# A change to a kernel

A Trainium2 kernel in Tile. Each change is traced through the code before it is run; then its result is given, and at the end why.

## The inputs

From the reference program:

~~~python
D_MODEL = 2048
BATCH = 1
SEQ = 256
DEPTH = 2
HEAD_DIM = 64
MIX_WIDTH = D_MODEL
RW_WIDTH = MIX_WIDTH // 2
AT_WIDTH = MIX_WIDTH - RW_WIDTH
RW_HEADS = RW_WIDTH // HEAD_DIM
AT_HEADS = AT_WIDTH // HEAD_DIM
GQA_GROUP = 4
AT_KV_HEADS = AT_HEADS // GQA_GROUP
KV_WIDTH = AT_KV_HEADS * HEAD_DIM
DECAY_RANK = max(32, int(round(1.8 * D_MODEL ** 0.5 / 32)) * 32)
ICLR_RANK = DECAY_RANK
WINDOW = 128
BLOCK = 128
ROPE_THETA = 10000.0
NORM_EPS = 1e-6
LNX_EPS = 64e-5
RW_SHIFT_WIDTH = 3 * RW_WIDTH + DECAY_RANK + ICLR_RANK
IN_COLS = RW_SHIFT_WIDTH + RW_WIDTH + AT_WIDTH + 2 * KV_WIDTH + AT_WIDTH
kernel_name = "hybrid_rwkv7_swa_sink_encoder"
_drawn_inputs = setup_inputs
def setup_inputs(seed: int = 0) -> dict:
    key = jax.random.key(seed)
    ks = jax.random.split(key, 18)
    f32 = jnp.float32
    nrm = lambda k, shape, s: jax.random.normal(k, shape, f32) * s
    x = nrm(ks[0], (BATCH, SEQ, D_MODEL), 1.0)
    positions = (jnp.arange(SEQ, dtype=jnp.int32)[None, :]
                 + jax.random.randint(ks[1], (BATCH, 1), 0, 1024, dtype=jnp.int32))
    norm_g = 1.0 + nrm(ks[2], (DEPTH, D_MODEL), 0.02)
    w_in = nrm(ks[3], (DEPTH, D_MODEL, IN_COLS), D_MODEL ** -0.5)
    shift_mu = jax.random.uniform(ks[4], (DEPTH, 2, RW_SHIFT_WIDTH), f32, 0.0, 0.5)
    profile = jnp.tile(-6.5 + 5.0 * jnp.linspace(0.0, 1.0, HEAD_DIM, dtype=f32) ** 0.85, RW_HEADS)
    w0 = profile + nrm(ks[5], (DEPTH, 2, RW_WIDTH), 0.1)
    decay_up = nrm(ks[6], (DEPTH, 2, DECAY_RANK, RW_WIDTH), 0.5 * DECAY_RANK ** -0.5)
    a0 = nrm(ks[7], (DEPTH, 2, RW_WIDTH), 0.1)
    iclr_up = nrm(ks[8], (DEPTH, 2, ICLR_RANK, RW_WIDTH), 0.5 * ICLR_RANK ** -0.5)
    k_k = 0.85 + nrm(ks[9], (DEPTH, RW_WIDTH), 0.02)
    k_a = 1.0 + nrm(ks[10], (DEPTH, RW_WIDTH), 0.02)
    r_k = nrm(ks[11], (DEPTH, RW_HEADS, HEAD_DIM), 0.1)
    lnx_g = 1.0 + nrm(ks[12], (DEPTH, RW_WIDTH), 0.02)
    lnx_b = nrm(ks[13], (DEPTH, RW_WIDTH), 0.02)
    sink = nrm(ks[14], (DEPTH, AT_HEADS), 0.5)
    w_out = nrm(ks[15], (DEPTH, MIX_WIDTH, D_MODEL), MIX_WIDTH ** -0.5)
    final_g = 1.0 + nrm(ks[16], (D_MODEL,), 0.02)
    return {"x": x, "positions": positions, "norm_g": norm_g, "w_in": w_in, "shift_mu": shift_mu,
            "w0": w0, "decay_up": decay_up, "a0": a0, "iclr_up": iclr_up, "k_k": k_k, "k_a": k_a,
            "r_k": r_k, "lnx_g": lnx_g, "lnx_b": lnx_b, "sink": sink, "w_out": w_out,
            "final_g": final_g}
def setup_inputs(seed=0):
    import zlib
    import numpy as np
    out = dict(_drawn_inputs(seed))
    spreads = {}
    factors = {'decay_up': 4.253,
     'k_k': 5.065,
     'k_a': 4.067,
     'lnx_g': 4.904,
     'lnx_b': 4.629,
     'sink': 8.0,
     'final_g': 2.905}
    for name, (base, spread) in spreads.items():
        noise = np.random.default_rng([zlib.crc32(name.encode()), seed]).standard_normal(out[name].shape)
        drawn = base * np.exp(spread * noise) if base else spread * noise
        out[name] = jnp.asarray(drawn.astype(out[name].dtype))
    for name, factor in factors.items():
        out[name] = (out[name] * factor).astype(out[name].dtype)
    return out
~~~

## The kernel

This version passes the check below. Parts that the changes do not touch are left out, as marked.

~~~python
from contextlib import ExitStack
import numpy as np
import concourse.bass as bass
import concourse.tile as tile
from concourse import mybir
from concourse._compat import with_exitstack
F32 = mybir.dt.float32
F32R = mybir.dt.float32r
F16 = mybir.dt.float16
U8 = mybir.dt.uint8
I32 = mybir.dt.int32
AF = mybir.ActivationFunctionType
ALU = mybir.AluOpType
AX = mybir.AxisListType
PSUM = bass.MemoryType.PSUM
D = 2048
T = 256
DEPTH = 2
RW = 1024
NKT = D // 128
NP = 8
RANK = 96
NORM_EPS = 1e-6
LNX_EPS = 64e-5
CHUNK = 64
NC = T // CHUNK
DECAY_C = -0.5 * float(np.exp(-0.5))
NEG = -1e30
P_NG, P_MU0, P_MU1, P_KK, P_KA, P_RK, P_LG, P_LB, P_A0 = 0, 16, 42, 68, 76, 84, 92, 100, 108
P_N = 124
NSH = 26
def _layout():
    names = ["ident", "ones", "bones", "bones2", "cen", "trif", "trib", "gmf", "gmb"]
    off = {n: 128 * i for i, n in enumerate(names)}
    n = 128 * len(names)
    off["band"] = n
    n += 512
    off["inv"] = n
    off["sgn"] = n + 1
    n += 2
    off["lvl"] = n
    n += 64 * len(LEVELS)
    off["eye"] = n
    return off, n + 64
MAGIC = 12582912.0
PI_IN = 3.1415925
def split_const(v, bits, n):
    parts = []
    rest = float(v)
    for i in range(n):
        q = 2.0 ** (int(np.floor(np.log2(abs(rest)))) - bits + 1)
        p = np.round(rest / q) * q if i < n - 1 else float(np.float32(rest))
        parts.append(float(p))
        rest -= p
    return parts
LEVELS = [1, 2, 4, 8, 16, 32]
C_OFF, C_N = _layout()
C_KEEP = C_OFF["lvl"]
# ... lines 59 to 95 left out
def hybrid_trunk_kernel(ctx, tc, xT, wi, wv, wo, par, fing, dup, iup, sink, pos, cst, out):
    nc = tc.nc
    V, A, G, PE, SY = nc.vector, nc.scalar, nc.gpsimd, nc.tensor, nc.sync
    def pool(name, bufs, **kw):
        return ctx.enter_context(tc.tile_pool(name=name, bufs=bufs, **kw))
    ctx.enter_context(tc.manual_schedule(engines={mybir.EngineType.PE}))
    cp = pool("cp", 1)
    wrp = pool("wrp", 3)
    wsp = pool("wsp", 2)
    sp = pool("sp", 1)
    big = pool("big", 4)
    dram = pool("dram", 1, space=bass.MemoryType.DRAM)
    ps_main = pool("ps_main", 3, space=PSUM)
    ps_c = pool("ps_c", 1, space=PSUM)
    ps_w = pool("ps_w", 3, space=PSUM)
    def wbank(name):
        return ps_w.tile([128, 512], F32, tag="w", name=name)
    def st(tag, shape, dt=F32, bufs=1):
        return sp.tile([128, *shape], dt, tag=tag, name=tag, bufs=bufs)
    half = (slice(0, 64), slice(64, 128))
    NL = len(LEVELS)
    PR = cp.tile([128, DEPTH, P_N], F32, name="PR")
    C = cp.tile([128, C_KEEP], F32, name="C")
    cc = lambda n, w=128: C[:, C_OFF[n] : C_OFF[n] + w]
    ident, ones, bones, bones2, cen = (cc(n) for n in ("ident", "ones", "bones", "bones2", "cen"))
# ... lines 121 to 123 left out
    def bigt(dt, name):
        return big.tile([128, NKT, T], dt, tag="big", name=name)
    def x_square(ACC, x, k):
        if k == 0:
            A.activation(ACC, x, AF.Square)
        else:
            sq = st("mf", [T])
            A.activation(sq, x, AF.Square)
            V.tensor_tensor(ACC, ACC, sq, op=ALU.add)
    def x_split(XH, XL, x, k, l):
        g = PR[:, l, P_NG + k : P_NG + k + 1]
        A.activation(XH[:, k, :], x, AF.Copy, scale=g)
        V.scalar_tensor_tensor(XL[:, k, :], x, g, XH[:, k, :].bitcast(F32), op0=ALU.mult, op1=ALU.subtract)
    def rms(ACC):
        pr = wbank("pr")
        for b in range(2):
            PE.matmul(pr[:, b : b + 1], ACC[:, b * 128 : (b + 1) * 128], ones[:, 0:1], start=True, stop=True)
        rt = st("rt", [2])
        V.tensor_scalar(rt, pr[:, 0:2], 1.0 / D, NORM_EPS, op0=ALU.mult, op1=ALU.add)
        G.tensor_tensor(rt, rt, mhalf[:, 0:2], op=ALU.pow)
        dg = st("dg", [2, 128])
        pb = wbank("pb")
        for b in range(2):
            V.tensor_scalar(dg[:, b, :], ident, rt[:, b : b + 1], None, op0=ALU.mult)
            PE.matmul(pb[:, b * 128 : (b + 1) * 128], ones, dg[:, b, :], start=True, stop=True)
        rb = st("rb", [T])
        A.activation(rb, pb[:, 0:T], AF.Copy)
        return rt, rb
    def wload(src):
        raw = wrp.tile([128, 1024], F32, tag="raw", name="raw")
        SY.dma_start(out=raw, in_=src)
        return raw
    def wsplit(raw):
        hi = wsp.tile([128, 1024], F32R, tag="hi", name="hi")
        lo = wsp.tile([128, 1024], F32R, tag="lo", name="lo")
        A.activation(hi, raw, AF.Copy)
        V.tensor_tensor(lo, raw, hi.bitcast(F32), op=ALU.subtract)
        return hi, lo
    def halves(src, first=None):
        return [lambda: wsplit(first if first is not None else wload(src[0])), lambda: wsplit(wload(src[1]))]
    class Stream:
        def __init__(self):
            self.q = []
            self.ready = None
        def add(self, load, steps, done=None):
            self.q.append((load, steps, done))
        def left(self):
            return sum(len(x[1]) for x in self.q)
        def run(self, n=None):
            n = self.left() if n is None else n
            while n > 0 and self.q:
                load, steps, done = self.q[0]
                w = self.ready if self.ready is not None else load()
                self.ready = None
                if not isinstance(w, list):
                    w = [w]
                if len(w) == 1:
                    w.append(self.q[1][0]() if len(self.q) > 1 else None)
                while steps and n > 0:
                    steps.pop(0)(w[0])
                    n -= 1
                if steps:
                    self.ready = w
                else:
                    self.q.pop(0)
                    self.ready = w[1]
                    if done:
                        done()
    S = Stream()
    def gemm(src, rh, rl, evac, first=None, begin=None):
        box = []
        def step(kk):
            def f(w):
                if not box:
                    box.append(ps_main.tile([128, T], F32, tag="m", name="pm"))
                    if begin:
                        begin()
                pm = box[0]
                k = kk % 8
                wh, wl = w[0][:, k * 128 : (k + 1) * 128], w[1][:, k * 128 : (k + 1) * 128]
                PE.matmul(pm, wh, rh[:, kk, :], start=(kk == 0), stop=False)
                PE.matmul(pm, wh, rl[:, kk, :], start=False, stop=False)
                PE.matmul(pm, wl, rh[:, kk, :], start=False, stop=(kk == 15))
            return f
        ld = halves(src, first)
        S.add(ld[0], [step(k) for k in range(8)])
        S.add(ld[1], [step(k) for k in range(8, 16)], lambda: evac(box[0]))
    first_w = wload(wi[0, 0, 0])
    XH, XL = bigt(F32R, "XH"), bigt(F32R, "XL")
    ACC = st("acc", [T])
    SY.dma_start(out=PR, in_=par.rearrange("l p n -> p l n"))
    xs = []
    for k in range(NKT):
        x = st("x", [T], bufs=3)
        SY.dma_start(out=x, in_=xT[:, k, :])
        x_split(XH, XL, x, k, 0)
        x_square(ACC, x, k)
    SY.dma_start(out=C, in_=cst[:, 0:C_KEEP])
    mhalf = cp.tile([128, 4], F32, name="mhalf")
    V.memset(mhalf, -0.5)
    DP = cp.tile([128, DEPTH, NSH + 8 + 8 + 16], F32, name="DP")
    LV = cp.tile([128, NL, 512], U8, name="LV")
    EYE = cp.tile([128, 64], F16, name="EYE")
    FG = cp.tile([128, NKT], F32, name="FG")
    SK = cp.tile([128, DEPTH * 16], F32, name="SK")
    COS = cp.tile([128, T], F32, name="COS")
    SIN = cp.tile([128, T], F32, name="SIN")
    def setup():
        posi = st("t1", [T], I32, bufs=3)
        SY.dma_start(out=posi, in_=pos.to_broadcast([128, T]))
        SY.dma_start(out=FG, in_=fing)
        SY.dma_start(out=SK, in_=sink.to_broadcast([128, DEPTH * 16]))
        cin = st("mv", [C_N - C_KEEP], bufs=2)
        SY.dma_start(out=cin, in_=cst[:, C_KEEP:C_N])
        for l in range(DEPTH):
            s = DP[:, l, 0:NSH]
            V.tensor_tensor(s, PR[:, l, P_MU0 : P_MU0 + NSH], PR[:, l, P_MU1 : P_MU1 + NSH], op=ALU.add)
            V.tensor_scalar(s, s, -1.0, 1.0, op0=ALU.mult, op1=ALU.add)
            h = DP[:, l, NSH : NSH + 8]
            V.tensor_scalar(h, PR[:, l, P_KA : P_KA + 8], 0.5, None, op0=ALU.mult)
            V.tensor_scalar(DP[:, l, NSH + 8 : NSH + 16], h, -1.0, 1.0, op0=ALU.mult, op1=ALU.add)
            V.tensor_scalar(DP[:, l, NSH + 16 : NSH + 32], PR[:, l, P_A0 : P_A0 + 16], 0.5, None, op0=ALU.mult)
        V.tensor_scalar(SK, SK, 8.0, None, op0=ALU.mult)
        yield
        ang = st("g", [T], bufs=2)
        nn = st("g", [T], bufs=2)
        V.tensor_copy(ang, posi)
        V.tensor_scalar(ang, ang, C[:, C_OFF["inv"] : C_OFF["inv"] + 1], None, op0=ALU.mult)
        def reduce_by(dst, src, period, bits, shift):
            V.tensor_scalar(nn, src, 1.0 / period, shift, op0=ALU.mult, op1=ALU.add)
            V.tensor_scalar(nn, nn, MAGIC, MAGIC, op0=ALU.add, op1=ALU.subtract)
            cur = src
            for p in split_const(period, bits, 4):
                V.scalar_tensor_tensor(dst, nn, -p, cur, op0=ALU.mult, op1=ALU.add)
                cur = dst
        two_pi = 2.0 * np.pi
        reduce_by(ang, ang, two_pi * 4096.0, 7, 0.0)
        for dst, shift, add in ((SIN, 0.0, 0.0), (COS, 0.25, np.pi / 2)):
            reduce_by(dst, ang, two_pi, 11, shift)
            if add:
                V.tensor_scalar(dst, dst, float(add), None, op0=ALU.add)
            V.tensor_scalar(dst, dst, PI_IN, -PI_IN, op0=ALU.min, op1=ALU.max)
            A.activation(dst, dst, AF.Sin)
        V.tensor_scalar(SIN, SIN, C[:, C_OFF["sgn"] : C_OFF["sgn"] + 1], None, op0=ALU.mult)
        yield
        V.tensor_copy(
            LV.rearrange("p l (n x) -> p l n x", x=32),
            cin[:, 0 : 64 * NL].rearrange("p (l s x) -> p l s x", s=2, x=32)[:, :, 0, :].unsqueeze(2).to_broadcast([128, NL, 16, 32]),
        )
        V.tensor_copy(
            LV.rearrange("p l (n x) -> p l n x", x=32)[:, :, 8:16, :],
            cin[:, 0 : 64 * NL].rearrange("p (l s x) -> p l s x", s=2, x=32)[:, :, 1, :].unsqueeze(2).to_broadcast([128, NL, 8, 32]),
        )
        V.tensor_copy(EYE, cin[:, 64 * NL : 64 * NL + 64])
        yield
    def window(n, *gens):
        gens = [[iter(g), m, 0] for g, m in gens]
        groups = max([m for _, m, _ in gens], default=1)
        done = 0
        for i in range(groups):
            for e in gens:
                while e[2] * groups < (i + 1) * e[1]:
                    next(e[0], None)
                    e[2] += 1
            upto = n * (i + 1) // groups
            S.run(upto - done)
            done = upto
        for e in gens:
            for _ in e[0]:
                pass
    xin = xT
    for l in range(DEPTH):
        prm = lambda o, j: PR[:, l, o + j : o + j + 1]
        dpm = lambda o, j: DP[:, l, o + j : o + j + 1]
        rt, rb = rms(ACC)
        MH, ML = bigt(F32R, "MH"), bigt(F32R, "ML")
        ct = [0]
        def inproj(evac, first=None):
            s = wi[l, ct[0]]
            ct[0] += 1
            gemm(s, XH, XL, evac, first)
        def shift_evac(j, dst):
            def evac(pm):
                u = st("u", [T], bufs=2)
                V.tensor_tensor(u, pm, rb, op=ALU.mult)
                A.activation(dst, u, AF.Identity, scale=dpm(0, j))
                V.scalar_tensor_tensor(dst[:, 1:T], u[:, 0 : T - 1], prm(P_MU0, j), dst[:, 1:T], op0=ALU.mult, op1=ALU.add)
                V.scalar_tensor_tensor(dst[:, 0 : T - 1], u[:, 1:T], prm(P_MU1, j), dst[:, 0 : T - 1], op0=ALU.mult, op1=ALU.add)
            return evac
        def silu_evac(dst):
            def evac(pm):
                g = st("g", [T], bufs=2)
                th = st("g", [T], bufs=2)
                V.tensor_tensor(g, pm, rb, op=ALU.mult)
                A.activation(th, g, AF.Tanh, scale=0.5)
                V.scalar_tensor_tensor(dst, th, 1.0, g, op0=ALU.add, op1=ALU.mult)
            return evac
        def mix_split(j, y, g2):
            mf = st("mf", [T])
            V.scalar_tensor_tensor(mf, y, 0.5, g2, op0=ALU.mult, op1=ALU.mult)
            A.activation(MH[:, j, :], mf, AF.Copy)
            V.tensor_tensor(ML[:, j, :], mf, MH[:, j, :].bitcast(F32), op=ALU.subtract)
        TW = st("TW", [T])
        XA = st("XA", [T])
        xw = st("r", [T], bufs=3)
        def xw_evac(pm):
            shift_evac(24, xw)(pm)
            A.activation(TW[0:RANK, :], xw[0:RANK, :], AF.Tanh)
            V.memset(TW[RANK : RANK + 1, :], 1.0)
        inproj(xw_evac, first_w if l == 0 else None)
        inproj(shift_evac(25, XA))
        def pair_gemms(p, t):
            for n, b in (("k", 2), ("v", 3), ("r", 3), ("gr", 3)):
                t[n] = st(n, [T], bufs=b)
            iu = t["iu"] = st("iu", [2, 128], bufs=2)
            SY.dma_start(out=iu[0:RANK], in_=iup[l, :, :, p * 128 : (p + 1) * 128].rearrange("d r c -> r d c"))
            du = t["du"] = st("du", [2, 128], bufs=2)
            SY.dma_start(out=du[0 : RANK + 1], in_=dup[l, :, :, p * 128 : (p + 1) * 128].rearrange("d r c -> r d c"))
            inproj(shift_evac(p, t["k"]))
            inproj(shift_evac(8 + p, t["v"]))
            inproj(shift_evac(16 + p, t["r"]))
            inproj(silu_evac(t["gr"]))
        def scan_a(p, t):
            K, VV, R, iu, du = t["k"], t["v"], t["r"], t["iu"], t["du"]
            dd = lambda x: x.rearrange("p (d x) -> p d x", d=2)
            two = lambda x: x.unsqueeze(1).to_broadcast([128, 2, T])
            c8 = lambda x: x.rearrange("p (n j) -> p n j", j=64)
            pz = wbank("pz")
            for d in range(2):
                for b in range(2):
                    PE.matmul(pz[:, (2 * d + b) * 128 : (2 * d + b + 1) * 128], TW[0 : RANK + 1, b * 128 : (b + 1) * 128], du[0 : RANK + 1, d, :], start=True, stop=True)
            LW = st("lw", [2, 2, 128])
            lwf = LW.rearrange("p d b x -> p (d b x)")
            A.activation(lwf, pz, AF.Tanh, scale=0.5)
            V.tensor_scalar(lwf, lwf, 1.0, None, op0=ALU.add)
            pa = wbank("pa")
            for d in range(2):
                PE.matmul(pa[:, d * T : (d + 1) * T], iu[0:RANK, d, :], XA[0:RANK, :], start=True, stop=True)
            TH = st("th", [2 * T])
            for d in range(2):
                A.activation(TH[:, d * T : (d + 1) * T], pa[:, d * T : (d + 1) * T], AF.Tanh, scale=0.5, bias=dpm(NSH + 16, d * 8 + p))
            sq = st("t1", [T], bufs=3)
            A.activation(sq, K, AF.Square, scale=prm(P_KK, p))
            KR = st("kr", [T])
            A.activation(KR, K, AF.Identity, scale=prm(P_KK, p))
            yield
            pk = wbank("pk")
            PE.matmul(pk[:, 0:T], bones2, sq, start=True, stop=True)
            pl = wbank("pl")
            for d in range(2):
                for b in range(2):
                    PE.matmul(pl[:, d * 256 + b * 128 : d * 256 + (b + 1) * 128], LW[:, d, b, :], tri[d], start=True, stop=True)
            PP = st("pp", [2, NC, 64])
            IP = st("ip", [2, NC, 64])
            A.activation(PP.rearrange("p d c j -> p (d c j)"), pl, AF.Exp)
            A.activation(IP.rearrange("p d c j -> p (d c j)"), pl, AF.Exp, scale=-1.0)
            KD = st("kd", [T])
            V.reciprocal(KD, pk[:, 0:T])
            V.scalar_tensor_tensor(KD, KD, 0.5e24, KR, op0=ALU.min, op1=ALU.mult)
            yield
            MV = st("mv", [2, NC, 2, 64], bufs=2)
            BK = st("bk", [2, NC, 3, 64])
            km = st("km", [2 * T])
            kr4 = KR.rearrange("p (c j) -> p c j", j=64)
            V.scalar_tensor_tensor(MV[:, 0, :, 0, 1:64], PP[:, 0, :, 0:63], -1.0, kr4[:, :, 1:64], op0=ALU.mult, op1=ALU.mult)
            V.scalar_tensor_tensor(MV[:, 1, :, 0, 0:63], PP[:, 1, :, 1:64], -1.0, kr4[:, :, 0:63], op0=ALU.mult, op1=ALU.mult)
            A.activation(MV[:, 0, :, 0, 0:1], kr4[:, :, 0:1], AF.Copy, scale=-1.0)
            A.activation(MV[:, 1, :, 0, 63:64], kr4[:, :, 63:64], AF.Copy, scale=-1.0)
            A.activation(km, TH, AF.Identity, scale=dpm(NSH, p), bias=dpm(NSH + 8, p))
            V.scalar_tensor_tensor(dd(TH), dd(TH), 1.0, two(KD), op0=ALU.add, op1=ALU.mult)
            BK8 = BK.rearrange("p d c s j -> p (d c) s j")
            IP8 = IP.rearrange("p d c j -> p (d c) j")
            V.tensor_tensor(BK8[:, :, 1, :], c8(TH), IP8, op=ALU.mult)
            V.tensor_tensor(dd(km), dd(km), two(K), op=ALU.mult)
            V.tensor_tensor(BK8[:, :, 2, :], c8(km), IP8, op=ALU.mult)
            A.activation(BK8[64:128, :, 0, :], BK8[64:128, :, 2, :], AF.Copy)
            V.tensor_tensor(
                MV[:, :, :, 1, :], R.rearrange("p (c j) -> p c j", j=64).unsqueeze(1).to_broadcast([128, 2, NC, 64]), PP, op=ALU.mult
            )
            PC = st("pc", [2, NC], bufs=2)
            A.activation(PC[:, 0, :], PP[:, 0, :, 63], AF.Copy)
            A.activation(PC[:, 1, :], PP[:, 1, :, 0], AF.Copy)
            yield
            GE = [st(f"ge{h}", [2, NC, 2, 64], bufs=2) for h in range(2)]
            AT = st("at", [2, NC, 64], F16)
            for d in range(2):
                for h in range(2):
                    pg = wbank("pg")
                    for c in range(NC):
                        PE.matmul(
                            pg[:, c * 128 : (c + 1) * 128],
# ... lines 415 to 418 left out
                    V.tensor_tensor(
                        GE[h][:, d].rearrange("p c s j -> p c (s j)"),
                        pg.rearrange("p (c x) -> p c x", c=NC),
                        gm[d].unsqueeze(1).to_broadcast([128, NC, 128]),
                        op=ALU.mult,
                    )
                yield
            for h in range(2):
                A.activation(AT[half[h]].rearrange("p d c j -> p (d c) j"), GE[h][half[h]].rearrange("p d c s j -> p (d c) s j")[:, :, 0, :], AF.Copy)
            TV = st("tv", [2, 2, NC * 64], F16)
            V.tensor_copy(TV.rearrange("p s d (c j) -> p (s d c) j", j=64), EYE.unsqueeze(1).to_broadcast([128, 16, 64]))
            yield
            hb = [(d, c, h) for d in range(2) for c in range(NC) for h in range(2)]
            Tm = lambda d: TV[:, d, d]
            Vm = lambda d: TV[:, 1 - d, d]
            for li, b in enumerate(LEVELS):
                sub = lambda x, o: x.rearrange("p (n two b) -> p n two b", two=2, b=b)[:, :, o, :]
                blk = lambda x: x.rearrange("p (n b) -> p n b", b=b)
                mk = [blk(LV[:, li, s * 256 : (s + 1) * 256]) for s in range(2)]
                pq = wbank("pq")
# ... lines 439 to 449 left out
                Q = st("q16", [2, NC * 64], F16)
# ... lines 451 to 470 left out
            FN = st("q16", [2, NC * 64], F16)
# ... lines 472 to 477 left out
            VF = st("vf", [2, NC * 64])
            for d in range(2):
                V.scalar_tensor_tensor(VF[:, d], Vm(d), 2.0, pn[:, d * T : (d + 1) * T], op0=ALU.mult, op1=ALU.add)
            for h in range(2):
                for d in range(2):
                    c3 = slice(1, 4) if d == 0 else slice(0, 3)
                    A.activation(GE[h][half[h], d, c3, 0, :], MV[half[h], d, c3, 0, :], AF.Copy)
            BT = st("bt", [2, 2, 3, 64])
            for h in range(2):
                pt = wbank("pt")
                for d in range(2):
                    for i in range(3):
                        PE.transpose(
                            pt[:, (d * 3 + i) * 64 : (d * 3 + i + 1) * 64],
                            BK[half[h], d, order[d][i], 1 - h : 3 - h, :].rearrange("p s j -> p (s j)"),
                            ident[half[h], half[h]],
                        )
                A.activation(BT[:, h].rearrange("p d i j -> p (d i j)"), pt[:, 0:384], AF.Copy)
            yield
            SUV = st("suv", [2, NC, 2, 64])
            pv = wbank("pv")
            for b in range(2):
                PE.matmul(pv[:, b * 128 : (b + 1) * 128], VV[:, b * 128 : (b + 1) * 128], cen, start=True, stop=True)
            for h in range(2):
                for q in range(2):
                    dst = SUV[half[1 - h], :, :, h, :].rearrange("p d (b q) j -> p d b q j", q=2)[:, :, :, q, :]
                    src = pv[half[q], 0:T].rearrange("p (b x) -> p b x", b=2)[:, :, h * 64 : h * 64 + 64]
                    for d in range(2):
                        if q:
                            A.activation(dst[:, d], src, AF.Copy)
                        else:
                            V.tensor_copy(dst[:, d], src)
            V.tensor_tensor(km[:, 0:T], km[:, 0:T], km[:, T : 2 * T], op=ALU.add)
            V.scalar_tensor_tensor(km[:, 0:T], km[:, 0:T], prm(P_RK, p), R, op0=ALU.mult, op1=ALU.mult)
            pb = wbank("pbn")
            PE.matmul(pb[:, 0:T], bones, km[:, 0:T], start=True, stop=True)
            bv = st("bv", [T], bufs=2)
            V.tensor_tensor(bv, pb[:, 0:T], VV, op=ALU.mult)
            t.update(GE=GE, MV=MV, VF=VF, BT=BT, SUV=SUV, PC=PC, bv=bv)
            yield
        order = (list(range(NC)), list(range(NC - 1, -1, -1)))
        cs = lambda c: slice(c * 64, (c + 1) * 64)
        def scan_b(p, t):
            GE, MV, VF, BT, SUV, PC, bv = (t[n] for n in ("GE", "MV", "VF", "BT", "SUV", "PC", "bv"))
            py = ps_c.tile([128, NC, 64], F32, tag="y", name="py")
            V.memset(py, 0.0)
            for i in range(NC):
                pc = ps_c.tile([128, 3, 2, 64], F32, tag="c", name="pcc")
# ... lines 526 to 532 left out
                RH = st("rh", [2, 64], bufs=2)
# ... lines 534 to 577 left out
            for c in range(NC):
                for h in range(2):
                    PE.matmul(pz[half[h], cs(c)], ysq[half[h], c, :], ident[half[h], half[h]], start=True, stop=True)
            Zt = st("t1", [T], bufs=3)
            A.activation(Zt, pz[:, 0:T], AF.Identity, scale=prm(P_LG, p), bias=prm(P_LB, p))
            V.tensor_tensor(Zt, Zt, bv, op=ALU.add)
            mix_split(p, Zt, t["gr"])
            yield
        NA, NB = 20, 18
        ts = [dict() for _ in range(NP)]
        pair_gemms(0, ts[0])
        if l == 0:
            window(32, (setup(), 3))
        S.run()
        for p in range(1, NP):
            pair_gemms(p, ts[p])
            window(S.left(), *([(scan_b(p - 2, ts[p - 2]), NB)] if p > 1 else []), (scan_a(p - 1, ts[p - 1]), NA))
        CR = st("cr", [T])
        SR = st("sr", [T])
        KA = st("KA", [2, T])
        VA = st("VA", [2, 256])
        def rope_evac(dst):
            def evac(pm):
                raw = st("u", [T], bufs=2)
                rot = st("rrot", [T])
                A.activation(raw, pm, AF.Copy)
                for q in range(4):
                    SY.dma_start(out=rot[q * 32 : q * 32 + 32, :], in_=raw[(q ^ 1) * 32 : (q ^ 1) * 32 + 32, :])
                V.tensor_tensor(raw, raw, CR, op=ALU.mult)
                V.tensor_tensor(rot, rot, SR, op=ALU.mult)
                V.tensor_tensor(dst, raw, rot, op=ALU.add)
            return evac
        def kv_gemms():
            V.tensor_tensor(CR, COS, rb, op=ALU.mult)
            V.tensor_tensor(SR, SIN, rb, op=ALU.mult)
            for m in range(2):
                inproj(rope_evac(KA[:, m, :]))
            pvs = []
            def step(kk, b):
                def f(w):
                    if not pvs:
                        pvs.extend(ps_main.tile([128, T], F32, tag="m", name="pva") for _ in range(2))
                    k = kk % 4
                    wh, wl = (x[:, k * 256 : (k + 1) * 256] for x in w)
                    tb = slice(b * 128, (b + 1) * 128)
                    PE.matmul(pvs[b], XH[:, kk, tb], wh, start=(kk == 0), stop=False)
                    PE.matmul(pvs[b], XH[:, kk, tb], wl, start=False, stop=False)
                    PE.matmul(pvs[b], XL[:, kk, tb], wh, start=False, stop=(kk == 15))
                return f
            def done():
                for b in range(2):
                    V.tensor_scalar(VA[:, b, :], pvs[b], rt[:, b : b + 1], None, op0=ALU.mult)
            for qt in range(4):
                S.add(
                    lambda qt=qt: wsplit(wload(wv[l, qt])),
                    [step(qt * 4 + k, b) for k in range(4) for b in range(2)],
                    done if qt == 3 else None,
                )
        def q_gemms(j, t):
            t["q"] = st("qa", [T], bufs=2)
            t["g"] = st("g2", [T], bufs=2)
            inproj(rope_evac(t["q"]))
            inproj(silu_evac(t["g"]))
        def attend(j, t):
            m, g = divmod(j, 4)
            QA = t["q"]
            po = ps_c.tile([128, T], F32, tag="c", name="po")
            Ss = []
            for h in range(2):
                hd = l * 16 + (2 * m + h) * 4 + g
                ps = wbank("pscr")
                for q in range(2):
                    PE.matmul(ps[:, q * 256 : (q + 1) * 256], QA[half[h], q * 128 : (q + 1) * 128], KA[half[h], m, :], start=True, stop=True)
                Sc = st("mv", [2, 264], bufs=2)
                mx = st("mx", [2], bufs=2)
                A.activation(Sc[:, :, 256:257], SK[:, hd : hd + 1].unsqueeze(1).to_broadcast([128, 2, 1]), AF.Copy)
                for q in range(2):
                    V.tensor_tensor_reduce(
                        out=Sc[:, q, 0:256], in0=ps[:, q * 256 : (q + 1) * 256], in1=band[:, q * 256 : (q + 1) * 256],
                        scale=1.0, scalar=-3e38, op0=ALU.add, op1=ALU.max, accum_out=mx[:, q : q + 1],
                    )
                V.tensor_scalar(mx, mx, SK[:, hd : hd + 1], -0.125, op0=ALU.max, op1=ALU.mult)
                den = st("den", [2], bufs=2)
                for q in range(2):
                    A.activation(Sc[:, q, 0:257], Sc[:, q, 0:257], AF.Exp, scale=0.125, bias=mx[:, q : q + 1], accum_out=den[:, q : q + 1])
                V.reciprocal(den, den)
                for q in range(2):
                    V.tensor_scalar(Sc[:, q, 0:256], Sc[:, q, 0:256], den[:, q : q + 1], None, op0=ALU.mult)
                Ss.append(Sc)
                yield
            for h in range(2):
                Sc = Ss[h]
                kv = 2 * m + h
                ppt = wbank("ppt")
                for kb in range(2):
                    for q in range(2):
                        PE.transpose(ppt[:, kb * 256 + q * 128 : kb * 256 + (q + 1) * 128], Sc[:, q, kb * 128 : (kb + 1) * 128], ident)
                PT = st("pp", [2, 256])
                A.activation(PT.rearrange("p a b -> p (a b)"), ppt, AF.Copy)
                yield
                for kb in range(2):
                    PE.matmul(po[half[h], :], VA[:, kb, kv * 64 : (kv + 1) * 64], PT[:, kb, :], start=(kb == 0), stop=(kb == 1))
            mix_split(8 + j, po, t["g"])
            yield
        tq = [dict() for _ in range(8)]
        kv_gemms()
        window(S.left(), (scan_b(NP - 2, ts[NP - 2]), NB), (scan_a(NP - 1, ts[NP - 1]), NA))
        q_gemms(0, tq[0])
        window(S.left(), (scan_b(NP - 1, ts[NP - 1]), NB))
        for j in range(1, 8):
            q_gemms(j, tq[j])
            window(S.left(), (attend(j - 1, tq[j - 1]), 5))
        last_layer = l + 1 == DEPTH
        ACC = st("acc", [T])
        if last_layer:
            X2 = bigt(F32, "X2")
        else:
            XH, XL = bigt(F32R, "XH"), bigt(F32R, "XL")
            xd = dram.tile([128, NKT, T], F32, tag="xd", name="xd")
        def out_evac(k):
            xs = []
            def begin():
                xs.append(st("x", [T], bufs=3))
                SY.dma_start(out=xs[0], in_=xin[:, k, :])
            def evac(pm):
                xo = xs[0]
                x = X2[:, k, :] if last_layer else xo
                V.tensor_tensor(x, pm, xo, op=ALU.add)
                if not last_layer:
                    x_split(XH, XL, x, k, l + 1)
                    SY.dma_start(out=xd[:, k, :], in_=x)
                x_square(ACC, x, k)
                if last_layer:
                    A.activation(x, x, AF.Identity, scale=FG[:, k : k + 1])
            return evac, begin
        for k in range(NKT):
            ev, be = out_evac(k)
            gemm(wo[l, k], MH, ML, ev, begin=be)
        window(7, (attend(7, tq[7]), 5))
        S.run()
        if not last_layer:
            xin = xd
    rt, rb = rms(ACC)
    for q in range(4):
        for k in range(4 * q, 4 * q + 4):
# ... lines 723 to 725 left out
_KV_HEADS = 4
def _arrays(x, positions, norm_g, w_in, shift_mu, w0, decay_up, a0, iclr_up, k_k, k_a, r_k, lnx_g, lnx_b, sink, w_out, final_g):
    f = lambda a: np.asarray(a)
    x, w_in, w_out, shift_mu = f(x), f(w_in), f(w_out), f(shift_mu)
    L = w_in.shape[0]
    SH = 3 * RW + 2 * RANK
# ... lines 732 to 740 left out
    def tile_of(w, cols):
        t = np.zeros((L, D, 128), w.dtype)
        t[:, :, : len(cols)] = w[:, :, cols]
        return t.reshape(L, 2, 8, 128, 128).transpose(0, 1, 3, 2, 4).reshape(L, 2, 128, 1024)
# ... lines 745 to 750 left out
    wi = np.stack([tile_of(w_in, c) for c in tiles], 1)
# ... lines 752 to 783 left out
def kernel(**inputs):
    import concourse.bacc as bacc
    from concourse.bass_utils import run_bass_kernel_spmd
    arrays = {n: np.ascontiguousarray(a) for n, a in _arrays(**inputs).items()}
    nc = bacc.Bacc("TRN2", target_bir_lowering=False, num_devices=1)
    args = [nc.dram_tensor(n, a.shape, mybir.dt.from_np(a.dtype), kind="ExternalInput").ap() for n, a in arrays.items()]
    out = nc.dram_tensor("out", (128, NKT, T), F32, kind="ExternalOutput").ap()
    with tile.TileContext(nc) as tc:
        hybrid_trunk_kernel(tc, *args, out)
    r = run_bass_kernel_spmd(nc, [arrays], core_ids=[0])
    o = np.asarray(r.results[0]["out"])
    return np.ascontiguousarray(o.transpose(1, 0, 2).reshape(D, T).T).reshape(1, T, D)
~~~

## The check

Each version is built for the chip and then run in the instruction-level simulator with its race detector on. The run must end, and the outputs must be finite and agree with the reference within bounds. A version can fail by a data race, a semaphore race, a deadlock, NaN or inf, wrong values, a read of memory that it has not written, or a refusal by the build. The simulator fills memory that was never written with NaN and refuses most reads of bytes that still belong to an earlier tile. Tile gives a tile its slot at its first write; tiles of one tag take their slots in the order in which the code first writes them, while other ready work may be reordered; a deadlock over slots is found when the kernel is built.

## Change 1, to the kernel above

~~~diff
--- before.py
+++ after.py
@@ -29,6 +29,11 @@
 P_NG, P_MU0, P_MU1, P_KK, P_KA, P_RK, P_LG, P_LB, P_A0 = 0, 16, 42, 68, 76, 84, 92, 100, 108
 P_N = 124
 NSH = 26
+QG0 = 2 + 4 * 8 + 2
+GROUPS = 16
+STAGE_B = (14, 0.05, 1.0)
+STAGE_I = (16, 0.0, 1.0)
+STAGE_P = (4, 0.3, 0.7)
 def _layout():
     names = ["ident", "ones", "bones", "bones2", "cen", "trif", "trib", "gmf", "gmb"]
     off = {n: 128 * i for i, n in enumerate(names)}
@@ -105,9 +110,9 @@
     sp = pool("sp", 1)
     big = pool("big", 4)
     dram = pool("dram", 1, space=bass.MemoryType.DRAM)
-    ps_main = pool("ps_main", 3, space=PSUM)
+    ps_main = pool("ps_main", 2, space=PSUM)
     ps_c = pool("ps_c", 1, space=PSUM)
-    ps_w = pool("ps_w", 3, space=PSUM)
+    ps_w = pool("ps_w", 4, space=PSUM)
     def wbank(name):
         return ps_w.tile([128, 512], F32, tag="w", name=name)
     def st(tag, shape, dt=F32, bufs=1):
@@ -214,7 +219,7 @@
     SY.dma_start(out=PR, in_=par.rearrange("l p n -> p l n"))
     xs = []
     for k in range(NKT):
-        x = st("x", [T], bufs=3)
+        x = st("vg", [T], bufs=8)
         SY.dma_start(out=x, in_=xT[:, k, :])
         x_split(XH, XL, x, k, 0)
         x_square(ACC, x, k)
@@ -233,7 +238,7 @@
         SY.dma_start(out=posi, in_=pos.to_broadcast([128, T]))
         SY.dma_start(out=FG, in_=fing)
         SY.dma_start(out=SK, in_=sink.to_broadcast([128, DEPTH * 16]))
-        cin = st("mv", [C_N - C_KEEP], bufs=2)
+        cin = st("mv", [C_N - C_KEEP], bufs=3)
         SY.dma_start(out=cin, in_=cst[:, C_KEEP:C_N])
         for l in range(DEPTH):
             s = DP[:, l, 0:NSH]
@@ -276,31 +281,27 @@
         )
         V.tensor_copy(EYE, cin[:, 64 * NL : 64 * NL + 64])
         yield
-    def window(n, *gens):
-        gens = [[iter(g), m, 0] for g, m in gens]
-        groups = max([m for _, m, _ in gens], default=1)
+    def window(groups, *gens, n=None):
+        n = S.left() if n is None else n
+        gens = [[iter(g), m, a, b, 0] for g, m, a, b in gens]
         done = 0
         for i in range(groups):
             for e in gens:
-                while e[2] * groups < (i + 1) * e[1]:
+                while e[4] < e[1] and (e[2] + (e[3] - e[2]) * e[4] / e[1]) * groups < i + 1 - 1e-6:
                     next(e[0], None)
-                    e[2] += 1
+                    e[4] += 1
             upto = n * (i + 1) // groups
             S.run(upto - done)
             done = upto
-        for e in gens:
-            for _ in e[0]:
-                pass
     xin = xT
     for l in range(DEPTH):
         prm = lambda o, j: PR[:, l, o + j : o + j + 1]
         dpm = lambda o, j: DP[:, l, o + j : o + j + 1]
-        rt, rb = rms(ACC)
         MH, ML = bigt(F32R, "MH"), bigt(F32R, "ML")
         ct = [0]
-        def inproj(evac, first=None):
-            s = wi[l, ct[0]]
-            ct[0] += 1
+        def inproj(evac, first=None, at=None):
+            s = wi[l, QG0 + at if at is not None else ct[0]]
+            ct[0] += at is None
             gemm(s, XH, XL, evac, first)
         def shift_evac(j, dst):
             def evac(pm):
@@ -325,16 +326,22 @@
             V.tensor_tensor(ML[:, j, :], mf, MH[:, j, :].bitcast(F32), op=ALU.subtract)
         TW = st("TW", [T])
         XA = st("XA", [T])
-        xw = st("r", [T], bufs=3)
+        xw = st("kr", [T], bufs=4)
         def xw_evac(pm):
             shift_evac(24, xw)(pm)
             A.activation(TW[0:RANK, :], xw[0:RANK, :], AF.Tanh)
             V.memset(TW[RANK : RANK + 1, :], 1.0)
         inproj(xw_evac, first_w if l == 0 else None)
         inproj(shift_evac(25, XA))
+        S.run(12)
+        rt, rb = rms(ACC)
+        order = (list(range(NC)), list(range(NC - 1, -1, -1)))
+        cs = lambda c: slice(c * 64, (c + 1) * 64)
         def pair_gemms(p, t):
-            for n, b in (("k", 2), ("v", 3), ("r", 3), ("gr", 3)):
-                t[n] = st(n, [T], bufs=b)
+            for n in ("k", "r"):
+                t[n] = st("kr", [T], bufs=4)
+            for n in ("v", "gr"):
+                t[n] = st("vg", [T], bufs=8)
             iu = t["iu"] = st("iu", [2, 128], bufs=2)
             SY.dma_start(out=iu[0:RANK], in_=iup[l, :, :, p * 128 : (p + 1) * 128].rearrange("d r c -> r d c"))
             du = t["du"] = st("du", [2, 128], bufs=2)
@@ -343,7 +350,7 @@
             inproj(shift_evac(8 + p, t["v"]))
             inproj(shift_evac(16 + p, t["r"]))
             inproj(silu_evac(t["gr"]))
-        def scan_a(p, t):
+        def scan_p(p, t):
             K, VV, R, iu, du = t["k"], t["v"], t["r"], t["iu"], t["du"]
             dd = lambda x: x.rearrange("p (d x) -> p d x", d=2)
             two = lambda x: x.unsqueeze(1).to_broadcast([128, 2, T])
@@ -352,8 +359,8 @@
             for d in range(2):
                 for b in range(2):
                     PE.matmul(pz[:, (2 * d + b) * 128 : (2 * d + b + 1) * 128], TW[0 : RANK + 1, b * 128 : (b + 1) * 128], du[0 : RANK + 1, d, :], start=True, stop=True)
-            LW = st("lw", [2, 2, 128])
-            lwf = LW.rearrange("p d b x -> p (d b x)")
+            lwf = st("lw", [2 * T])
+            LW = lwf.rearrange("p (d b x) -> p d b x", d=2, b=2)
             A.activation(lwf, pz, AF.Tanh, scale=0.5)
             V.tensor_scalar(lwf, lwf, 1.0, None, op0=ALU.add)
             pa = wbank("pa")
@@ -364,7 +371,7 @@
                 A.activation(TH[:, d * T : (d + 1) * T], pa[:, d * T : (d + 1) * T], AF.Tanh, scale=0.5, bias=dpm(NSH + 16, d * 8 + p))
             sq = st("t1", [T], bufs=3)
             A.activation(sq, K, AF.Square, scale=prm(P_KK, p))
-            KR = st("kr", [T])
+            KR = st("kkr", [T])
             A.activation(KR, K, AF.Identity, scale=prm(P_KK, p))
             yield
             pk = wbank("pk")
@@ -381,9 +388,9 @@
             V.reciprocal(KD, pk[:, 0:T])
             V.scalar_tensor_tensor(KD, KD, 0.5e24, KR, op0=ALU.min, op1=ALU.mult)
             yield
-            MV = st("mv", [2, NC, 2, 64], bufs=2)
+            MV = st("mv", [2, NC, 2, 64], bufs=3)
             BK = st("bk", [2, NC, 3, 64])
-            km = st("km", [2 * T])
+            km = st("lw", [2 * T])
             kr4 = KR.rearrange("p (c j) -> p c j", j=64)
             V.scalar_tensor_tensor(MV[:, 0, :, 0, 1:64], PP[:, 0, :, 0:63], -1.0, kr4[:, :, 1:64], op0=ALU.mult, op1=ALU.mult)
             V.scalar_tensor_tensor(MV[:, 1, :, 0, 0:63], PP[:, 1, :, 1:64], -1.0, kr4[:, :, 0:63], op0=ALU.mult, op1=ALU.mult)
@@ -400,10 +407,20 @@
             V.tensor_tensor(
                 MV[:, :, :, 1, :], R.rearrange("p (c j) -> p c j", j=64).unsqueeze(1).to_broadcast([128, 2, NC, 64]), PP, op=ALU.mult
             )
-            PC = st("pc", [2, NC], bufs=2)
+            PC = st("pc", [2, NC], bufs=3)
             A.activation(PC[:, 0, :], PP[:, 0, :, 63], AF.Copy)
             A.activation(PC[:, 1, :], PP[:, 1, :, 0], AF.Copy)
             yield
+            V.tensor_tensor(km[:, 0:T], km[:, 0:T], km[:, T : 2 * T], op=ALU.add)
+            V.scalar_tensor_tensor(km[:, 0:T], km[:, 0:T], prm(P_RK, p), R, op0=ALU.mult, op1=ALU.mult)
+            pb = wbank("pbn")
+            PE.matmul(pb[:, 0:T], bones, km[:, 0:T], start=True, stop=True)
+            bv = st("bv", [T], bufs=3)
+            V.tensor_tensor(bv, pb[:, 0:T], VV, op=ALU.mult)
+            t.update(BK=BK, MV=MV, PC=PC, bv=bv)
+            yield
+        def scan_i(p, t):
+            VV, BK, MV = t["v"], t["BK"], t["MV"]
             GE = [st(f"ge{h}", [2, NC, 2, 64], bufs=2) for h in range(2)]
             AT = st("at", [2, NC, 64], F16)
             for d in range(2):
@@ -422,11 +439,24 @@
                         gm[d].unsqueeze(1).to_broadcast([128, NC, 128]),
                         op=ALU.mult,
                     )
-                yield
+                if d == 0:
+                    yield
+            BT = st("bt", [2, 2, 3, 64], bufs=2)
+            for h in range(2):
+                pt = wbank("pt")
+                for d in range(2):
+                    for i in range(3):
+                        PE.transpose(
+                            pt[:, (d * 3 + i) * 64 : (d * 3 + i + 1) * 64],
+                            BK[half[h], d, order[d][i], 1 - h : 3 - h, :].rearrange("p s j -> p (s j)"),
+                            ident[half[h], half[h]],
+                        )
+                A.activation(BT[:, h].rearrange("p d i j -> p (d i j)"), pt[:, 0:384], AF.Copy)
             for h in range(2):
                 A.activation(AT[half[h]].rearrange("p d c j -> p (d c) j"), GE[h][half[h]].rearrange("p d c s j -> p (d c) s j")[:, :, 0, :], AF.Copy)
             TV = st("tv", [2, 2, NC * 64], F16)
             V.tensor_copy(TV.rearrange("p s d (c j) -> p (s d c) j", j=64), EYE.unsqueeze(1).to_broadcast([128, 16, 64]))
+            t.update(GE=GE, BT=BT)
             yield
             hb = [(d, c, h) for d in range(2) for c in range(NC) for h in range(2)]
             Tm = lambda d: TV[:, d, d]
@@ -482,18 +512,8 @@
                 for d in range(2):
                     c3 = slice(1, 4) if d == 0 else slice(0, 3)
                     A.activation(GE[h][half[h], d, c3, 0, :], MV[half[h], d, c3, 0, :], AF.Copy)
-            BT = st("bt", [2, 2, 3, 64])
-            for h in range(2):
-                pt = wbank("pt")
-                for d in range(2):
-                    for i in range(3):
-                        PE.transpose(
-                            pt[:, (d * 3 + i) * 64 : (d * 3 + i + 1) * 64],
-                            BK[half[h], d, order[d][i], 1 - h : 3 - h, :].rearrange("p s j -> p (s j)"),
-                            ident[half[h], half[h]],
-                        )
-                A.activation(BT[:, h].rearrange("p d i j -> p (d i j)"), pt[:, 0:384], AF.Copy)
-            yield
+            yield
+            t["VF"] = VF
             SUV = st("suv", [2, NC, 2, 64])
             pv = wbank("pv")
             for b in range(2):
@@ -507,16 +527,8 @@
                             A.activation(dst[:, d], src, AF.Copy)
                         else:
                             V.tensor_copy(dst[:, d], src)
-            V.tensor_tensor(km[:, 0:T], km[:, 0:T], km[:, T : 2 * T], op=ALU.add)
-            V.scalar_tensor_tensor(km[:, 0:T], km[:, 0:T], prm(P_RK, p), R, op0=ALU.mult, op1=ALU.mult)
-            pb = wbank("pbn")
-            PE.matmul(pb[:, 0:T], bones, km[:, 0:T], start=True, stop=True)
-            bv = st("bv", [T], bufs=2)
-            V.tensor_tensor(bv, pb[:, 0:T], VV, op=ALU.mult)
-            t.update(GE=GE, MV=MV, VF=VF, BT=BT, SUV=SUV, PC=PC, bv=bv)
-            yield
-        order = (list(range(NC)), list(range(NC - 1, -1, -1)))
-        cs = lambda c: slice(c * 64, (c + 1) * 64)
+            t["SUV"] = SUV
+            yield
         def scan_b(p, t):
             GE, MV, VF, BT, SUV, PC, bv = (t[n] for n in ("GE", "MV", "VF", "BT", "SUV", "PC", "bv"))
             py = ps_c.tile([128, NC, 64], F32, tag="y", name="py")
@@ -583,21 +595,31 @@
             V.tensor_tensor(Zt, Zt, bv, op=ALU.add)
             mix_split(p, Zt, t["gr"])
             yield
-        NA, NB = 20, 18
         ts = [dict() for _ in range(NP)]
-        pair_gemms(0, ts[0])
+        def scans(w):
+            gens = []
+            if 0 <= w - 3 < NP:
+                gens.append((scan_b(w - 3, ts[w - 3]), *STAGE_B))
+            if 0 <= w - 2 < NP:
+                gens.append((scan_i(w - 2, ts[w - 2]), *STAGE_I))
+            if 0 <= w - 1 < NP:
+                gens.append((scan_p(w - 1, ts[w - 1]), *STAGE_P))
+            return gens
         if l == 0:
-            window(32, (setup(), 3))
-        S.run()
-        for p in range(1, NP):
-            pair_gemms(p, ts[p])
-            window(S.left(), *([(scan_b(p - 2, ts[p - 2]), NB)] if p > 1 else []), (scan_a(p - 1, ts[p - 1]), NA))
-        CR = st("cr", [T])
-        SR = st("sr", [T])
+            window(8, (setup(), 3, 0, 0.5))
+        for w in range(NP):
+            pair_gemms(w, ts[w])
+            window(GROUPS, *scans(w))
         KA = st("KA", [2, T])
         VA = st("VA", [2, 256])
+        rope = []
         def rope_evac(dst):
             def evac(pm):
+                if not rope:
+                    rope.extend((st("TW", [T]), st("XA", [T])))
+                    V.tensor_tensor(rope[0], COS, rb, op=ALU.mult)
+                    V.tensor_tensor(rope[1], SIN, rb, op=ALU.mult)
+                CR, SR = rope
                 raw = st("u", [T], bufs=2)
                 rot = st("rrot", [T])
                 A.activation(raw, pm, AF.Copy)
@@ -608,10 +630,6 @@
                 V.tensor_tensor(dst, raw, rot, op=ALU.add)
             return evac
         def kv_gemms():
-            V.tensor_tensor(CR, COS, rb, op=ALU.mult)
-            V.tensor_tensor(SR, SIN, rb, op=ALU.mult)
-            for m in range(2):
-                inproj(rope_evac(KA[:, m, :]))
             pvs = []
             def step(kk, b):
                 def f(w):
@@ -633,22 +651,25 @@
                     [step(qt * 4 + k, b) for k in range(4) for b in range(2)],
                     done if qt == 3 else None,
                 )
-        def q_gemms(j, t):
-            t["q"] = st("qa", [T], bufs=2)
-            t["g"] = st("g2", [T], bufs=2)
-            inproj(rope_evac(t["q"]))
-            inproj(silu_evac(t["g"]))
+            for m in range(2):
+                inproj(rope_evac(KA[:, m, :]))
+        tq = [dict() for _ in range(8)]
+        def q_gemm(j):
+            tq[j]["q"] = st("kr", [T], bufs=4)
+            inproj(rope_evac(tq[j]["q"]), at=2 * j)
+        def g_gemm(j):
+            tq[j]["g"] = st("vg", [T], bufs=8)
+            inproj(silu_evac(tq[j]["g"]), at=2 * j + 1)
         def attend(j, t):
             m, g = divmod(j, 4)
             QA = t["q"]
-            po = ps_c.tile([128, T], F32, tag="c", name="po")
             Ss = []
             for h in range(2):
                 hd = l * 16 + (2 * m + h) * 4 + g
                 ps = wbank("pscr")
                 for q in range(2):
                     PE.matmul(ps[:, q * 256 : (q + 1) * 256], QA[half[h], q * 128 : (q + 1) * 128], KA[half[h], m, :], start=True, stop=True)
-                Sc = st("mv", [2, 264], bufs=2)
+                Sc = st("mv", [2, 264], bufs=3)
                 mx = st("mx", [2], bufs=2)
                 A.activation(Sc[:, :, 256:257], SK[:, hd : hd + 1].unsqueeze(1).to_broadcast([128, 2, 1]), AF.Copy)
                 for q in range(2):
@@ -665,28 +686,38 @@
                     V.tensor_scalar(Sc[:, q, 0:256], Sc[:, q, 0:256], den[:, q : q + 1], None, op0=ALU.mult)
                 Ss.append(Sc)
                 yield
+            PT = []
             for h in range(2):
-                Sc = Ss[h]
-                kv = 2 * m + h
                 ppt = wbank("ppt")
                 for kb in range(2):
                     for q in range(2):
-                        PE.transpose(ppt[:, kb * 256 + q * 128 : kb * 256 + (q + 1) * 128], Sc[:, q, kb * 128 : (kb + 1) * 128], ident)
-                PT = st("pp", [2, 256])
-                A.activation(PT.rearrange("p a b -> p (a b)"), ppt, AF.Copy)
+                        PE.transpose(ppt[:, kb * 256 + q * 128 : kb * 256 + (q + 1) * 128], Ss[h][:, q, kb * 128 : (kb + 1) * 128], ident)
+                PT.append(st("ip" if h else "pp", [2, 256]))
+                A.activation(PT[h].rearrange("p a b -> p (a b)"), ppt, AF.Copy)
                 yield
+            po = wbank("po")[:, 0:T]
+            for h in range(2):
+                kv = 2 * m + h
                 for kb in range(2):
-                    PE.matmul(po[half[h], :], VA[:, kb, kv * 64 : (kv + 1) * 64], PT[:, kb, :], start=(kb == 0), stop=(kb == 1))
+                    PE.matmul(po[half[h], :], VA[:, kb, kv * 64 : (kv + 1) * 64], PT[h][:, kb, :], start=(kb == 0), stop=(kb == 1))
             mix_split(8 + j, po, t["g"])
             yield
-        tq = [dict() for _ in range(8)]
+        def attends(*js):
+            for j in js:
+                yield from attend(j, tq[j])
         kv_gemms()
-        window(S.left(), (scan_b(NP - 2, ts[NP - 2]), NB), (scan_a(NP - 1, ts[NP - 1]), NA))
-        q_gemms(0, tq[0])
-        window(S.left(), (scan_b(NP - 1, ts[NP - 1]), NB))
-        for j in range(1, 8):
-            q_gemms(j, tq[j])
-            window(S.left(), (attend(j - 1, tq[j - 1]), 5))
+        window(GROUPS, *scans(NP))
+        for j in range(4):
+            q_gemm(j)
+        window(GROUPS, *scans(NP + 1))
+        g_gemm(0), q_gemm(4), g_gemm(1), q_gemm(5)
+        window(GROUPS, *scans(NP + 2), (attends(0, 1), 10, 0.1, 1))
+        g_gemm(2), q_gemm(6), g_gemm(3), q_gemm(7)
+        window(GROUPS, (attends(2, 3), 10, 0, 1))
+        late = attends(4, 5, 6, 7)
+        for j in range(4, 8):
+            g_gemm(j)
+        window(GROUPS, (late, 20, 0.0, 1.1))
         last_layer = l + 1 == DEPTH
         ACC = st("acc", [T])
         if last_layer:
@@ -697,7 +728,7 @@
         def out_evac(k):
             xs = []
             def begin():
-                xs.append(st("x", [T], bufs=3))
+                xs.append(st("vg", [T], bufs=8))
                 SY.dma_start(out=xs[0], in_=xin[:, k, :])
             def evac(pm):
                 xo = xs[0]
@@ -713,7 +744,7 @@
         for k in range(NKT):
             ev, be = out_evac(k)
             gemm(wo[l, k], MH, ML, ev, begin=be)
-        window(7, (attend(7, tq[7]), 5))
+        window(4, (late, 2, 0, 0.5), n=8)
         S.run()
         if not last_layer:
             xin = xd
~~~

### Trace

1. Hunks in order.
 - Constants: `QG0`, `GROUPS`, stage triples.
 - PSUM: `ps_main` 3→2, `ps_w` 3→4.
 - `x` moves to tag `vg` (8 slots); `cin`, `MV`, `Sc` to `mv` (3).
 - `window` rewritten: fractional start and end, no final drain.
 - `rms` moves after `S.run(12)`; `inproj` gains `at`.
 - `xw`, `k`, `r`, `q` share `kr` (4); `v`, `gr`, `g`, `x` share `vg`; `KR` becomes `kkr`; `km` shares `lw`.
 - `scan_a` splits into `scan_p` and `scan_i`; `pc` and `bv` get 3 slots, `bt` 2; `BT` is built earlier.
 - `scans(w)` pipelines three stages; `CR`/`SR` take tags `TW`/`XA`; V columns come before the KA columns.
 - `q_gemm`, `g_gemm`, `attends`, `late`; `po` moves to `ps_w`; second `PT` uses `ip`.

2. Space. PSUM: 2 + tags y and c + 4 = 8 banks, as 3+2+3 was. SBUF per partition: gone are x 3, r 3, v 3, gr 3, k 2, old kr 1, km 2, cr and sr 2, qa 2, g2 2 = 23 KiB. Added are vg 8, kr 4, mv 4, kkr 1, bv 1, bt 3 = 21 KiB plus 32 bytes of pc. The total shrinks.

3. Does delaying `rms` expose an unset `rb`? `S.run(12)` issues 12 of the 16 steps of the `xw` product, so no evac runs. `rb` is then bound, and `DP` is written in setup's first step at group 0. With n=20 and 8 groups the running totals are 2, 5, so the evac comes in group 1, after `DP`. Setup's starts are 0, 1.33, 2.67, so all three calls run. `mhalf` and `C` are written before `rms`. In layer 1 the earlier `S.run()` has already written `XH` and `XL`. Closed.

4. With the drain gone, do the calls cover each generator?
 - `scan_p` has four yields, after `KR`, `KD`, `PC`, `bv`; starts are .3, .4, .5, .6 of 16 groups, so four calls run.
 - The old `scan_a` has eight printed yields outside the level loop against `NA` 20, which fits two per level over six levels. `scan_i` is then 1 + 1 + 12 + 1 + 1 = 16, and call 15 starts at 15.0 < 16. It runs.
 - `attend` has five yields; 10 and 10 calls fit, the last starting at 14.56 and 14.4.
 - `late`: call 18 starts at 15.84 and runs, call 19 at 16.72 does not. `window(4, (late, 2, 0, 0.5), n=8)` runs that one in group 0, before any output step.

5. `scan_b` gets 14 calls where `NB` was 18. The old `window` tolerated any number: `next(e[0], None)` ignores exhaustion and the drain finishes a remainder, so 18 was only pacing. The body is partly left out and its yields cannot be counted. Fourteen fits three per chunk and two in the tail; eighteen fits four per chunk and two. If it were really 18, `mix_split` would never run and `MH` would be read unwritten. The printed lines do not decide this; it stays a residual risk.

6. `mv`, window w: `MV` of w−1 is first written by `scan_p` call 2 (start 8.0, group 8). Live are w−3 in `scan_b` and w−2 in `scan_i`, so the third slot is free. In window 10 `scan_b(7)` holds one slot and `attends(0, 1)` hold two `Sc`. Both `Sc` are transposed before the next attend writes its own. `pc` and `bv` have the same lifetime and three slots. Closed.

7. `bk` has one slot. Does `scan_p(w-1)` wait on a later reader? `BK` is read in `scan_i` by the pg products and the moved `BT` transposes, in calls 0 and 1, groups 0 and 1. The new `BK` is written in group 8. The move of `BT` closes it, and `bt` with two slots lets the previous `BT` live on in `scan_b`. `ge0`/`ge1` hold w−3 and w−2 in two slots.

8. `vf` and `suv` have one slot each. `VF` of w−2 is written in `scan_i` call 14, group 14; `SUV` in call 15, group 15. Under the 14-step reading, `scan_b` call 11 starts at 12.7 (group 12) and call 13 at 14.9 (group 14, ahead of `scan_i` in the list). Old reads all precede the new writes in PE order. No cycle there.

9. `kr`, four slots. In window w, k and r of w−1 live until `scan_p` ends in group 9, with k and r of w: four. The q's: q0–q3 fill it in window 9, after `scan_p(7)` ended in window 8. q4 is evacuated at step 32 of 64 (group 7); attend 0 reads q0 in calls at .1 and .19 (groups 1 and 3). q5 comes at step 64; attend 1 reads q1 at .55 and .64. Window 11: q2 is read at 0 and .1 before q6 at step 32, q3 at .5 and .6 before q7. Closed.

10. `vg`, eight slots. In window w the worst live set is gr of w−3 to w and v of w−2 to w, seven. The g's start in window 10, when only gr7 remains. Output `x` tiles come in `begin`, after most g's are dead. Initial `x` tiles are consumed in turn.

11. `TW`/`XA` reuse. The last readers, pz and pa of `scan_p(7)`, are issued in group 4 of window 8. V columns take 32 steps and the first KA product 16, so `rope[0]` is written at step 48, group 11. `VA` is evacuated at step 32 from `pvs`, which hold both `ps_main` slots; the KA product can then take one. Layer 1 rewrites `TW` after the last q.

12. `lw`: `pl` reads `LW` in call 1 and `km` is written in call 2. `pp`/`ip`: `PT` starts in window 10, after `scan_p(7)`. `tile` index: 2 + 32 + 2 = 36 = `QG0`; q at 2j and g at 2j+1 keep the old order. `order` is now defined ahead of `scan_i`.

13. `ps_w`: every printed tile, `po` included, is consumed in the step that writes it; `pk` with `pl` needs two. The level loop and the `scan_b` tail may hold more, in hidden lines; the fourth bank serves the third generator. `po` writes partitions 0–63 and 64–127, different quadrants, so by the Trainium skill's PSUM page one `start` does not clear the other's bits. `mix_split` reads it on VectorE with one PSUM tensor input, which that page allows.

14. Forecast. No printed line shows a fault: each slot's last use comes before the next first write that needs it. The riskiest access is the rewrite of single-slot `VF`/`SUV` beside a running `scan_b`, closed by `STAGE_I` placing them in groups 14 and 15. What remains is the 14 calls of `scan_b`, where a shortfall would first show as a read of unwritten `MH`. The stage triples match every other generator, so a pass is the likelier outcome.

Verdict before the run: it passes the check (chance of passing: 77 in 100).

### Result

The version read memory that it had not written, or went out of bounds.

~~~text
RuntimeError: Attempt to read data for sbuf tensor vg_8722 (id: 820) accessed memory that's potentially conflicting with
  - vg_3482 (line 119, id: 364)
~~~

## Trying a fix

`vg_8722` (id 820) is the tile being read; its bytes still belong to `vg_3482` (line 119, id 364). Line and names give only the tag, but one `vg` consumer precedes its writer. `window(GROUPS, (late, 20, 0.0, 1.1))` spreads 64 steps over groups 0 to 15, four after each group's calls. `g4` is evacuated at step 16, the end of group 3. `attend(4)` calls `mix_split` in call 4, start 0.22 × 16 = 3.52: group 3, before those steps. Call 9 starts at 7.92, so `g5` is read in group 7, ahead of step 32. A read traced before the first write has nothing to wait for. The start must move later: 0.1 mends both reads on one line and leaves two calls, which the later `(late, 2, 0, 0.5)` asks for. The earlier attend windows read after their evacuations.

~~~diff
--- before.py
+++ after.py
@@ -718,5 +718,5 @@
         for j in range(4, 8):
             g_gemm(j)
-        window(GROUPS, (late, 20, 0.0, 1.1))
+        window(GROUPS, (late, 20, 0.1, 1.1))
         last_layer = l + 1 == DEPTH
         ACC = st("acc", [T])
~~~

Calls 4, 9 and 14 now start at 4.8, 8.8 and 12.8, after `g4`, `g5` and `g6` are written at the ends of groups 3, 7 and 11. Calls 18 and 19 fall to the last window, groups 0 and 1; two output steps precede call 19, and neither reads `MH` column 15. No space changes. The 14 calls of `scan_b`, whose yields are left out, remain the main risk of a hidden second fault. Chance of passing: 90 in 100.

The patched version passed the check.

The pass confirms that moving `late`'s start cures the fault: both multiplies now come after the evacuations they need, and no check is loosened. The patched version was not run on a chip. `late` now begins in group 1, and one more of its calls falls among the output steps. Queueing `g_gemm(4)` and `g_gemm(5)` in an earlier window could be another place to mend; that was not run. Which owner the earlier tile had stays unproven.

## Why change 1 failed

The rule is that a tile's first write must be traced before its read. It comes from the code and the message: Tile can order the read only after a write it has already seen. Before the change, `window(S.left(), (attend(j - 1, tq[j - 1]), 5))` ran only after the previous window had emptied the queue, so that pair's g was always written.

A chip would be harmed too (not run): the multiply precedes its producer, so the mix takes leftover bytes.

The trace in hindsight. Step 10 went wrong. For the g tiles it asked only whether the eight slots suffice ("The g's start in window 10, when only gr7 remains") and not whether each g is written before its reader. Step 4 computed `late`'s due times only to count calls, and step 9 paired attends 0 to 3 with their q tiles, but no attend with its g.

Pairing each `mix_split` call with the group that completes its g would have shown the read one `S.run` too early. The same test clears the earlier windows: attends 0 to 3 reach their mix in groups 7, 14, 6 and 14, while their g tiles are complete by groups 3, 11, 3 and 11.

Step 14's "No printed line shows a fault" falls with step 10. The `scan_b` shortfall feared in step 5 was not the failure: the patched version keeps `STAGE_B` and passes.

To carry over. When a change interleaves a consumer generator with the step queue that produces its operands, compute for every operand the group of its evacuation and the group of its first read, remembering that `window` calls generators before `S.run` in a group.
